# A change to a kernel

A Trainium2 kernel in Tile. Each change is traced through the code before it is run; then its result is given, and at the end why.

## The inputs

From the reference program:

~~~python
D_MODEL = 1024
BATCH = 1
SEQ = 1024
DEPTH = 2
GRID_W = 64
CTX_LEN = 256
N_MIXERS = 4
W_GROUP = D_MODEL // N_MIXERS
HEAD_DIM = 64
SHORT_CONV = 3
GDN_HEADS = W_GROUP // HEAD_DIM
GDN_CHUNK = 64
HY_BANDS = 16
HY_EMB = 2 * HY_BANDS + 1
HY_HIDDEN = 64
HY_FILTER_INIT = 0.005
HG_HEADS = W_GROUP // HEAD_DIM
HG_DK = HEAD_DIM
HG_CHUNK = 64
DA_HEADS = W_GROUP // HEAD_DIM
DA_DK = HEAD_DIM // 2
Q_BLOCK = 128
ROPE_THETA = 10000.0
D_FF = 4 * D_MODEL
EPS = 1e-6
GDN_COLS = 4 * W_GROUP + 4 * GDN_HEADS
HY_COLS = 3 * W_GROUP
HG_COLS = 5 * W_GROUP
DA_COLS = 3 * W_GROUP
GROUP_COLS = (GDN_COLS, HY_COLS, HG_COLS, DA_COLS)
P_IN = GDN_COLS + HY_COLS + HG_COLS + DA_COLS
kernel_name = 'hybrid_parallel_heads_flow_block'
~~~

The reference program's inputs, by name, type and shape:

~~~text
x: float32 [1, 1024, 1024]
c: float32 [1, 1024]
ctx: float32 [1, 256, 1024]
c_ctx: float32 [1024]
mod_w: float32 [2, 1024, 6144]
mod_b: float32 [2, 6144]
ln1_w: float32 [2, 1024]
ln2_w: float32 [2, 1024]
w_in: float32 [2, 1024, 3856]
gdn_conv_w: float32 [2, 3, 768]
gdn_a_log: float32 [2, 2, 4]
gdn_dt_bias: float32 [2, 2, 4]
gdn_norm_w: float32 [2, 64]
hy_conv_w: float32 [2, 3, 768]
hy_w1: float32 [2, 33, 64]
hy_b1: float32 [2, 64]
hy_f1: float32 [2, 64]
hy_w2: float32 [2, 64, 64]
hy_b2: float32 [2, 64]
hy_f2: float32 [2, 64]
hy_w3: float32 [2, 64, 1024]
hy_decay: float32 [2, 2, 256]
hy_bias: float32 [2, 2, 256]
hg_lb_raw: float32 [2, 256]
hg_norm_w: float32 [2, 64]
da_q_norm: float32 [2, 32]
da_k_norm: float32 [2, 32]
da_lam: float32 [2, 4, 32]
da_subln: float32 [2, 64]
w_out: float32 [2, 1024, 1024]
mlp_w1: float32 [2, 1024, 4096]
mlp_w2: float32 [2, 4096, 1024]
~~~

## The kernel

This version passes the check below. Parts that the changes do not touch are left out, as marked.

~~~python
import math
from contextlib import ExitStack
import numpy as np
import concourse.bass as bass
import concourse.tile as tile
from concourse import mybir
F32 = mybir.dt.float32
F32R = mybir.dt.float32r
U32 = mybir.dt.uint32
AF = mybir.ActivationFunctionType
ALU = mybir.AluOpType
AX = mybir.AxisListType
PSUM = bass.MemoryType.PSUM
DRAM = bass.MemoryType.DRAM
D = 1024
SEQ = 1024
CTX = 256
T = SEQ + CTX
DEPTH = 2
NT = T // 128
NLT = SEQ // 128
EPS = 1e-6
KT = D // 128
# ... lines 24 to 39 left out
TM = [("z", GDN0 + 768, 272), ("i", HG0 + 256, 256), ("v", DA0 + 512, 256), ("og", HG0 + 1024, 256)]
# ... lines 41 to 46 left out
def constants():
# ... lines 48 to 60 left out
    tri = [(p <= q), (p >= q)]
    strict = [(p > q), (p < q)]
    c["tri"] = np.stack([np.tile(a, (2, 1)) for a in tri], 1).reshape(128, 128)
# ... lines 64 to 88 left out
    for nm, n, R in (("l", SEQ, 4), ("c", CTX, 2)):
# ... lines 90 to 122 left out
def layouts(x, c, ctx, c_ctx, mod_w, mod_b, ln1_w, ln2_w, w_in, gdn_conv_w, gdn_a_log,
# ... lines 124 to 127 left out
    L = DEPTH
    def chan(a, n):
        return a.reshape(L, n, 128).transpose(0, 2, 1)
    o["xT"] = np.concatenate([x[0].T, ctx[0].T], axis=1).reshape(KT, 128, T)
    o["cv"] = np.stack([c[0], c_ctx], 1).reshape(KT, 128, 2).transpose(1, 0, 2)
    o["mod_w"] = mod_w.reshape(L, KT, 128, 48, 128).transpose(0, 3, 2, 1, 4)
    o["vec"] = np.concatenate([chan(mod_b, 48), chan(ln1_w, 8), chan(ln2_w, 8)], axis=2)
    cm = np.stack([w_in[:, :, CM_COL[n] + 128 * i:CM_COL[n] + 128 * i + 128] for n, i in CM], 1)
    o["w_cm"] = cm.reshape(L, len(CM), KT, 128, 128).transpose(0, 1, 3, 2, 4).reshape(L, len(CM), 128, 1024)
    tm = [w_in[:, :, a:a + w].reshape(L, KT, 128, w).transpose(0, 2, 1, 3).reshape(L, 128, KT * w) for _, a, w in TM]
    o["w_tm"] = np.concatenate(tm, axis=2)
    o["gcw"] = gdn_conv_w.reshape(L, 3, 6, 128).transpose(0, 3, 2, 1)
    o["ycw"] = hy_conv_w.reshape(L, 3, 6, 128).transpose(0, 3, 2, 1)
    o["gnw"] = np.broadcast_to(gdn_norm_w[:, None], (L, 128, 64))
    o["hnw"] = np.broadcast_to(hg_norm_w[:, None], (L, 128, 64))
    pcol = np.zeros((L, 128, 8), np.float32)
# ... lines 144 to 147 left out
    o["lam"] = np.broadcast_to(da_lam.reshape(L, 1, 128), (L, 128, 128))
    gp = np.zeros((L, 128, 16), np.float32)
    gp[:, :, :8] = gdn_a_log.reshape(L, 1, 8)
    gp[:, :, 8:] = gdn_dt_bias.reshape(L, 1, 8)
    o["gpar"] = gp
# ... lines 153 to 155 left out
    o["hyd"] = np.broadcast_to(hy_decay.reshape(L, 1, 512), (L, 128, 512))
    o["hysk"] = hy_bias.reshape(L, 4, 128).transpose(0, 2, 1)
    o["w_out"] = w_out.reshape(L, KT, 128, KT, 128).transpose(0, 3, 2, 1, 4).reshape(L, KT, 128, 1024)
    o["mlp_w1"] = mlp_w1.reshape(L, KT, 128, 32, 128).transpose(0, 3, 2, 1, 4).reshape(L, 32, 128, 1024)
    o["mlp_w2"] = mlp_w2.reshape(L, 8, 4, 128, KT, 128).transpose(0, 1, 4, 3, 2, 5).reshape(L, 8, KT, 128, 512)
    o["lbraw"] = hg_lb_raw.reshape(L, 2, 128).transpose(2, 0, 1)
    return {k: np.ascontiguousarray(v) for k, v in o.items()}
def run(g):
    for _ in g:
        pass
def weave(a, b, ratio):
    due = 0.0
    for w in a:
        yield w
        due += ratio * w
        while due > 0:
            n = next(b, None)
            if n is None:
                due = -1e9
            else:
                due -= n
                yield n
# ... lines 178 to 198 stand in the diff
        self.dbg, self.upto = dbg, upto
        self.done = set()
        self.pending = None
    def split(self, hi, lo, src, hi_eng=None, lo_eng=None):
        nc = self.nc
        (hi_eng or nc.scalar.copy)(hi, src)
        (lo_eng or nc.gpsimd).tensor_tensor(lo, src, hi.bitcast(F32), ALU.subtract)
    def mm3(self, ps, wh, wl, xh, xl, start, stop):
        nc = self.nc
        nc.tensor.matmul(ps, wh, xh, start=start, stop=False)
        nc.tensor.matmul(ps, wh, xl, start=False, stop=False)
        nc.tensor.matmul(ps, wl, xh, start=False, stop=stop)
    def weight(self, src, cols=1024, n=2):
# ... lines 212 to 214 left out
        for a in range(0, cols, c):
# ... lines 216 to 220 left out
            out.append((hi, lo))
        return out
    def big(self, name="pbig"):
        return self.ps.tile([128, 512], F32, tag="big", name=name, bufs=self.nbig) if self.nbig else self.m(name)
    def aux(self, name="paux"):
        return self.m(name)
    def setup(self, es):
        nc, tc = self.nc, self.tc
        self.cp = es.enter_context(tc.tile_pool(name="const", bufs=1))
        self.dp = es.enter_context(tc.tile_pool(name="scratch", bufs=1, space=DRAM))
        nc.scalar.preload_act_table_set("natural_log_exp_and_others")
        self.c = {}
        for k in ("ident", "bones64", "bones32", "ones32", "mean", "sel", "rperm", "tri", "btri", "bstrict", "half"):
            src = self.i["c_" + k]
            t = self.cp.tile(list(src.shape), F32, tag="c_" + k, name="c_" + k)
# ... lines 236 to 243 left out
    def silu_small(self, pool, y, x):
        nc = self.nc
        t = pool.tile(list(x.shape), F32, tag="sil", name="sil")
        nc.vector.tensor_scalar_max(t, x, -40.0)
        nc.scalar.activation(t, t, AF.Exp, scale=-1.0)
        nc.scalar.activation(t, t, AF.Ln, bias=1.0)
        nc.scalar.activation(t, t, AF.Exp, scale=-1.0)
# ... lines 251 to 267 left out
    def mods(self, l, ns, name, side, step=1):
        nc = self.nc
        M = self.Ms[l]
        with self.tc.tile_pool(name=name, bufs=2, side=side, reuse_waits="tile") as mp:
# ... lines 272 to 287 left out
            for n0 in ns[::step]:
# ... lines 289 to 298 left out
                if n0 % 4 == 0:
                    rows = mp.tile([128, 4, 128], F32, tag="modr", name="modr", bufs=1)
# ... lines 301 to 305 left out
    def norm_mod(self, pool, tmp, xs, A, B, toks, name):
        hh, hl = self.norm_tiles(pool, name)
# ... lines 308 to 310 left out
        return [[pool.tile([128, T], F32R, tag=f"{name}{x}{k}", name=f"{name}{x}{k}") for k in range(KT)] for x in "hl"]
    def norm(self, tmp, xs, A, B, toks, hh, hl):
        nc = self.nc
        for a, n in CHUNKS:
# ... lines 315 to 330 left out
            for k in range(KT):
                t = tmp.tile([128, 512], F32, tag="nt", name="t")[:, :n]
                nc.vector.scalar_tensor_tensor(t, xs[k][:, a:e], A[:, k, v:v + 1], r, ALU.mult, ALU.mult)
                nc.scalar.activation(hh[k][:, a:e], t, AF.Identity, bias=B[:, k, v:v + 1])
                nc.vector.scalar_tensor_tensor(hl[k][:, a:e], t, B[:, k, v:v + 1], hh[k][:, a:e].bitcast(F32), ALU.add, ALU.subtract)
                yield n / 512
    def scratch(self, l):
        S = self.S = {}
        for n in CM_COL:
            if n in ("hf", "hb"):
                S["k" + n] = self.dram(f"k{n}_{l}", [128, 2, T])
                S["l" + n] = self.dram(f"l{n}_{l}", [128, T // 64, 2, 2, 64])
            elif n in ("dq", "dk"):
                S[n] = self.dram(f"{n}_{l}", [2, 128, 2, T])
            elif n[0] != "g":
                S[n] = self.dram(f"{n}_{l}", [128, 2, T])
        g = self.dram(f"g_{l}", [128, 6, T])
        S["gk"], S["gv"], S["gq"] = [g[:, 2 * j:2 * j + 2] for j in range(3)]
        for n in list(S):
# ... lines 350 to 352 left out
        for n, a, w in TM:
            S[n] = self.dram(f"{n}_{l}", [128, NT, w])
        for k in range(KT):
            S["o", k] = self.dram(f"o{k}_{l}", [128, T])
    def project(self, l, tp, hh, hl, names):
        nc, S = self.nc, self.S
        full = l < DEPTH - 1
        units = []
        stops = []
        for name in names:
            if name is None:
                stops.append(len(units))
                continue
            off = 0
            for nm, _, w in TM:
                if nm == name:
                    src = self.i["w_tm"][l, :, 4 * off * 2:4 * off * 2 + 8 * w]
                    units.append((name, w, src, 8 * w, 4))
                off += w
            for mi, (nm, i) in enumerate(CM):
                if nm == name:
                    units.append((name, i, self.i["w_cm"][l, mi], 1024, 2))
        ws = [self.weight(*units[0][2:])]
# ... lines 376 to 382 stand in the diff
            if len(wt) == 4:
                yield from self.project_tok(l, tp, hh, hl, name, i, wt)
                continue
            toks = T if full or name in ("gk", "gv", "hf", "hb", "dk") else SEQ
            chunks = [(a, n) for a, n in CHUNKS if a < toks]
            u = tp.tile([128, T], F32, tag="u", name="u", bufs=2)
            for a, n in chunks:
                p = self.big("pproj")
                for k in range(KT):
                    wh, wl = wt[k // 4]
                    sl = slice(128 * (k % 4), 128 * (k % 4) + 128)
                    self.mm3(p[:, :n], wh[:, sl], wl[:, sl], hh[k][:, a:a + n], hl[k][:, a:a + n], k == 0, k == KT - 1)
                nc.scalar.copy(u[:, a:a + n], p[:, :n])
                yield n / 512
            self.flush()
            self.pending = lambda name=name, i=i, u=u, chunks=chunks: [
                getattr(self, "post_" + name[0])(l, tp, name, i, u, a, n) for a, n in chunks]
        self.flush()
# ... lines 401 to 404 left out
    def project_tok(self, l, tp, hh, hl, name, w, wt):
        nc, S = self.nc, self.S
        full = l < DEPTH - 1
        nt = NT if full or name in ("i", "v", "z") else NLT
        for t0 in range(0, nt, 2):
            t1 = t0 + 2
            out = tp.tile([128, T], F32, tag="u", name="tm", bufs=2)[:, :2 * w].rearrange("p (t c) -> p t c", t=2)
            c0 = 256 if (name == "z" and t0 >= NLT and not full) else 0
            for t in range(t0, t1):
                p = self.big("pproj")
                sl = slice(128 * t, 128 * t + 128)
                for k in range(KT):
# ... lines 417 to 419 left out
                    nc.tensor.matmul(p[:, :w - c0], hh[k][:, sl], wh[:, b + c0:b + w], start=first, stop=False)
                    nc.tensor.matmul(p[:, :w - c0], hl[k][:, sl], wh[:, b + c0:b + w], start=False, stop=False)
                    nc.tensor.matmul(p[:, :w - c0], hh[k][:, sl], wl[:, b + c0:b + w], start=False, stop=last)
                nc.scalar.copy(out[:, t - t0, c0:], p[:, :w - c0])
                yield 0.5
            self.flush()
            def post(t0=t0, t1=t1, out=out, c0=c0):
                if name in ("z", "og") and c0 == 0:
                    y = self.e(tp, 2).rearrange("p (t c) -> p t c", t=2)
                    self.silu(tp, y, out[:, :, :256])
                    yv = y.rearrange("p t (h e) -> p (t h) e", e=64)
                    nw = self.P["gnw" if name == "z" else "hnw"]
                    nc.vector.tensor_mul(yv, yv, nw.unsqueeze(1).to_broadcast([128, 8, 64]))
# ... lines 433 to 435 left out
                elif name != "og":
                    nc.sync.dma_start(S[name][:, t0:t1], out)
            self.pending = post
    def e(self, tp, i, n=512):
        return tp.tile([128, 512], F32, tag=f"e{i}", name=f"e{i}", bufs=2 if i < 3 else 1)[:, :n]
# ... lines 441 to 447 left out
        nc.scalar.activation(t, t, AF.Exp, scale=-1.0)
        nc.scalar.activation(t, t, AF.Ln, bias=1.0)
        nc.scalar.activation(t, t, AF.Exp, scale=-1.0)
# ... lines 451 to 474 left out
        nc.scalar.activation(r, r, AF.Exp, scale=-0.5)
# ... lines 476 to 491 left out
    def post_h(self, l, tp, name, i, u, a, n):
# ... lines 493 to 502 left out
        nc.scalar.activation(t, t, AF.Exp, scale=-1.0)
# ... lines 504 to 506 left out
        nc.scalar.activation(key, key, AF.Exp, scale=-1.0)
        ls = self.e(tp, 0, n)
# ... lines 509 to 524 left out
    def post_d(self, l, tp, name, i, u, a, n):
# ... lines 526 to 541 left out
        hl = tp.tile([128, 2, 512], F32R, tag="lf", name="dhl", bufs=1)
        self.split(hl[:, 0, :n], hl[:, 1, :n], y, lo_eng=nc.vector)
        nc.sync.dma_start(self.S[name, i][:, :, a:a + n].rearrange("x p t -> p x t"), hl[:, :, :n].bitcast(F32))
    def gdn(self, l):
        nc, tc, S = self.nc, self.tc, self.S
        full = l < DEPTH - 1
        NQ = NT if full else NLT
        es = ExitStack()
        def pool(name, bufs):
            return tc.tile_pool(name=f"{name}{l}", bufs=bufs, reuse_waits="tile")
        gp = es.enter_context(pool("gdn", 1))
        g = gp.tile([128, NT, 8], F32, tag="g", name="g")
        be = gp.tile([128, 2, NT, 8], F32, tag="be", name="be")
# ... lines 555 to 557 left out
        gls = gp.tile([128, 20, 2, 2], F32, tag="gls", name="gls")
        attn = self.dram(f"attn_{l}", [NT, 128, 512])
        kvd = self.dram(f"kvd_{l}", [NT, 128, 512])
        mtd = self.dram(f"mtd_{l}", [NT, 128, 512])
        ld = self.dram(f"ld_{l}", [128, 2, NT, 4, 64])
        nd = self.dram(f"nd_{l}", [128, NT, 4, 32])
        md = self.md
        S["ld"], S["nd"], S["md"], S["mtd"], S["kvd"], S["attn"] = ld, nd, md, mtd, kvd, attn
        tri = self.c["tri"].rearrange("p (d t) -> p d t", d=2)
        btri = self.c["btri"].rearrange("p (d t) -> p d t", d=2)
        bstrict = self.c["bstrict"].rearrange("p (d t) -> p d t", d=2)
        half = self.c["half"].rearrange("p (d t) -> p d t", d=2)
        gpar = self.P["gpar"]
        def at_block(t, d, b, cp, n0, n):
            row = 2 * NT * 256
            o0 = (64 * cp + 32 * b) * row + d * NT * 256 + 64 * n0 + 32 * b
            return bass.AP(t.tensor, t.offset + o0, [[64, n], [row, 32], [1, 32]])
        with pool("gda", 2) as tp:
            ab = tp.tile([128, NT, 16], F32, tag="ab", name="ab", bufs=1)
            nc.sync.dma_start(ab, S["z"][:, :, 256:])
            x = tp.tile([128, NT, 8], F32, tag="x", name="x", bufs=1)
            t = tp.tile([128, NT, 8], F32, tag="t", name="t", bufs=1)
            ea = tp.tile([128, 8], F32, tag="ea", name="ea", bufs=1)
            nc.scalar.activation(ea, gpar[:, 0:8], AF.Exp)
            nc.vector.tensor_add(x, ab[:, :, 0:8], gpar[:, 8:16].unsqueeze(1).to_broadcast([128, NT, 8]))
            nc.scalar.activation(t, x, AF.Abs)
            nc.scalar.activation(t, t, AF.Exp, scale=-1.0)
            nc.scalar.activation(t, t, AF.Ln, bias=1.0)
            nc.vector.scalar_tensor_tensor(t, x, 0.0, t, ALU.max, ALU.add)
            nc.vector.scalar_tensor_tensor(g, t, -1.0, ea.unsqueeze(1).to_broadcast([128, NT, 8]), ALU.mult, ALU.mult)
            nc.vector.tensor_scalar_max(t, ab[:, :, 8:16], -40.0)
            nc.scalar.activation(t, t, AF.Exp, scale=-1.0)
            nc.scalar.activation(t, t, AF.Ln, bias=1.0)
            nc.scalar.activation(be[:, :, :, 0:4], t.rearrange("p t (d h) -> p d t h", d=2), AF.Exp, scale=-1.0)
            pg = self.m("pg")
            for d in range(2):
                gd = g[:, :, 4 * d:4 * d + 4]
                nc.tensor.matmul(pg[:, 40 * d:40 * d + 40], btri[:, d], gd, start=True, stop=True)
                nc.tensor.matmul(pg[:, 80 + 40 * d:120 + 40 * d], bstrict[:, d], gd, start=True, stop=True)
                nc.tensor.matmul(pg[:, 160 + 80 * d:240 + 80 * d], half[:, d], g, start=True, stop=True)
            nc.scalar.activation(be[:, :, :, 4:8], pg[:, :80].rearrange("p (d t h) -> p d t h", d=2, h=4), AF.Exp)
            nc.scalar.activation(esuf.rearrange("p d t h -> p (d t h)"), pg[:, 80:160], AF.Exp)
            for hf in range(2):
                v = pg[:, 160 + 80 * hf:240 + 80 * hf].rearrange("p (td hp q) -> p td hp q", hp=2, q=2)
                for q in range(2):
                    nc.scalar.activation(egl[64 * q:64 * q + 64, hf].rearrange("p t d h -> p (t d) h"),
                                         v[64 * q:64 * q + 64, :, :, q], AF.Exp)
            steps = [(16 + i, 19 - i) for i in range(4)] + [(i, 15 - i) for i in range(16)]
            for cp in range(2):
                r = slice(64 * cp, 64 * cp + 64)
                for s0, t0, n in ((0, 8, 2), (4, 0, 8)):
                    sl = slice(s0 + cp, s0 + 2 * n, 2)
                    nc.gpsimd.tensor_copy(bes[r, sl], be[r, 0, t0:t0 + n])
                    nc.gpsimd.tensor_copy(gls[:, sl, 0], egl[:, cp, t0:t0 + n, 0])
                for si in range(1 - cp, 20, 2):
                    ti = steps[si][1] // 2
# ... lines 614 to 670 stand in the diff
            for cp in range(2):
                for b in range(2):
                    r = slice(64 * cp + 32 * b, 64 * cp + 32 * b + 32)
# ... lines 674 to 717 stand in the diff
                    MT = tp.tile([128, 2, 4, 64], F32, tag="MT", name="MT", bufs=3)
                    nc.sync.dma_start(MT, md[:, :, ti])
                    pv = self.m("pv")
                    for cp in range(2):
                        for d in range(2):
                            a, e = 64 * cp + 32 * d, 64 * cp + 32 * (1 - d)
                            for h in range(4):
                                nc.tensor.matmul(pv[e:e + 32, 32 * h:32 * h + 32], LT[a:a + 32, 4 * ti + h],
                                                 nat[a:a + 32, 4 * ti + h], start=True, stop=True)
# ... lines 727 to 734 left out
                                nc.tensor.matmul(pw[e:e + 32, 32 * h:32 * h + 32], vt[a:a + 32, 32 * h:32 * h + 32],
                                                 MT[a:a + 32, d, h, c0:c0 + 32], start=True, stop=True)
                    for cp in range(2):
                        for d in range(2):
                            e = 64 * cp + 32 * d
                            (nc.scalar.copy if d else nc.vector.tensor_copy)(
                                MT[e:e + 32, d, :, 32 * (1 - d):32 * (1 - d) + 32],
                                pw[e:e + 32, :128].rearrange("p (h c) -> p h c", h=4))
# ... lines 743 to 752 stand in the diff
        cache = {}
        def ready(ti, d):
            if (ti, d) in cache:
                return cache[ti, d]
            kv = st.tile([128, 512], F32, tag="kv", name="kv", bufs=4)
            nc.sync.dma_start(kv, kvd[ti])
            MT = st.tile([128, 256], F32, tag="MT", name="MT", bufs=5)
            nc.sync.dma_start(MT, mtd[ti, :, 256 * d:256 * d + 256])
            k4 = kv[:, 0:256].rearrange("p (h k) -> p h k", h=4)
            yk = st.tile([128, 4, 64], F32, tag="yk", name="yk")
            kg = st.tile([128, 4, 64], F32, tag="kg", name="kg", bufs=5)
            nc.gpsimd.tensor_tensor(yk, k4, be[:, d, ti, 4:8].unsqueeze(2).to_broadcast([128, 4, 64]), ALU.mult)
            nc.gpsimd.tensor_tensor(kg, k4, esuf[:, d, ti].unsqueeze(2).to_broadcast([128, 4, 64]), ALU.mult)
            pw = self.m2("pwT")
            for cp in range(2):
                r = slice(64 * cp, 64 * cp + 64)
                for h in range(4):
                    hp, q = h // 2, h % 2
                    nc.tensor.matmul(pw[64 * q:64 * q + 64, cp, 64 * hp:64 * hp + 64], yk[r, h], MT[r, 64 * h:64 * h + 64],
# ... lines 772 to 774 left out
            qT = at = None
            if ti < NQ:
                at = st.tile([128, 256], F32, tag="at", name="at", bufs=5)
                nc.sync.dma_start(at, attn[ti, :, 256 * d:256 * d + 256])
                qT = st.tile([128, 2, 128], F32, tag="qT", name="qT", bufs=5)
                nc.sync.dma_start(qT, S["gq"][:, :, 128 * ti:128 * ti + 128])
            cache[ti, d] = (kv, MT, kg, wT, qT, at)
            return cache[ti, d]
        for si, cs in enumerate(steps):
            S0, S1 = Sb[si % 2], Sb[1 - si % 2]
            want = full or si >= 4
            info = []
            for d in range(2):
                ti, cp = cs[d] // 2, cs[d] % 2
                info.append((d, ti, cp, slice(64 * cp, 64 * cp + 64), *ready(ti, d)))
            pvn = self.m("pvn")
            for d, ti, cp, r, kv, MT, kg, wT, qT, at in info:
                for h in range(4):
                    nc.tensor.matmul(pvn[r, 64 * h:64 * h + 64], MT[r, 64 * h:64 * h + 64],
                                     kv[r, 256 + 64 * h:320 + 64 * h], start=(h == 0), stop=False)
                for hp in range(2):
                    nc.tensor.matmul(pvn[r, 128 * hp:128 * hp + 128], wT[:, cp, 64 * hp:64 * hp + 64], S0[:, d, hp],
                                     start=False, stop=(hp == 1))
            vn = st.tile([128, 4, 64], F32, tag="vn", name="vn", bufs=3)
            nc.vector.tensor_tensor(vn, pvn[:, :256].rearrange("p (h v) -> p h v", h=4),
                                    bes[:, si, 0:4].unsqueeze(2).to_broadcast([128, 4, 64]), ALU.mult)
            if si < len(steps) - 1:
                pkv = self.m2("pkv")
                for d, ti, cp, r, kv, MT, kg, wT, qT, at in info:
                    for h in range(4):
                        hp, q = h // 2, h % 2
                        nc.tensor.matmul(pkv[64 * q:64 * q + 64, d, 64 * hp:64 * hp + 64], kg[r, h], vn[r, h],
# ... lines 807 to 843 left out
    def hgrn(self, l):
        nc, tc, S = self.nc, self.tc, self.S
        full = l < DEPTH - 1
        NQ = NT if full else NLT
        es = ExitStack()
        def pool(name, bufs):
            return tc.tile_pool(name=f"{name}{l}", bufs=bufs, reuse_waits="tile")
        gp = es.enter_context(pool("hg", 1))
# ... lines 852 to 856 left out
        Sb = [[gp.tile([128, 2, 128], F32, tag=f"S{d}{b}", name=f"S{d}{b}") for b in range(2)] for d in range(2)]
# ... lines 858 to 876 left out
    def hg_tile(self, l, tp, d, si, ti, want, lmat, msk, o, A, Sb, seen):
        nc, S = self.nc, self.S
        tk = slice(128 * ti, 128 * ti + 128)
        nm = "hf" if d == 0 else "hb"
# ... lines 881 to 892 left out
            nc.tensor.transpose(pl[:, 128 * ci:128 * ci + 128], lf[:, ci // 2, ci % 2], self.c["ident"])
        lfT = tp.tile([128, 4, 128], F32R, tag="lfT", name="lfT")
        nc.scalar.copy(lfT.rearrange("p c x -> p (c x)"), pl)
        X = tp.tile([128, 8, 2, 128], F32, tag="E", name="X")
# ... lines 897 to 918 left out
        pk = self.m("pkd")
        for i in range(2):
            nc.tensor.transpose(pk[:, 128 * i:128 * i + 128], X[:, 7, i], self.c["ident"])
        kd = tp.tile([128, 256], F32, tag="kd", name="kd")
        nc.scalar.copy(kd, pk[:, :256])
        if want:
            s0, t0 = (0, 32) if d == 0 else (32, 0)
            ps = self.m2("psc").rearrange("p b (i m t) -> p (b i) m t", i=2, t=32)
# ... lines 927 to 973 left out
        if want:
            if ti in seen:
                nc.vector.tensor_add(o[:, ti], o[:, ti], po[:, :256])
            else:
                nc.scalar.copy(o[:, ti], po[:, :256])
                seen.add(ti)
        yield 0.3
    def attn(self, l):
        nc, tc, S, P = self.nc, self.tc, self.S, self.P
        full = l < DEPTH - 1
        NQ = NT if full else NLT
        scale = 32 ** -0.5
        lam_init = 0.8 - 0.6 * math.exp(-0.3 * l)
        es = ExitStack()
        gp = es.enter_context(tc.tile_pool(name=f"da{l}", bufs=1, reuse_waits="tile"))
        tp = es.enter_context(tc.tile_pool(name=f"dat{l}", bufs=2, reuse_waits="tile"))
        lt = gp.tile([128, 2, 32], F32, tag="lt", name="lt")
        lp = P["lam"].rearrange("p (a b e) -> p a b e", a=2, b=2)
        nc.vector.tensor_mul(lt, lp[:, :, 0], lp[:, :, 1])
        le = gp.tile([128, 2], F32, tag="le", name="le")
        nc.vector.tensor_reduce(le, lt, AX.X, ALU.add)
        nc.scalar.activation(le, le, AF.Exp)
        nlam = gp.tile([128, 1], F32, tag="nlam", name="nlam")
        nc.vector.tensor_sub(nlam, le[:, 1:2], le[:, 0:1])
        nc.vector.tensor_scalar_add(nlam, nlam, -lam_init)
        sw = gp.tile([128, 1], F32, tag="sw", name="sw")
        nc.vector.tensor_scalar_mul(sw, P["pcol"][:, 2:3], -0.5 / 64 * (1.0 - lam_init))
        vt = gp.tile([128, NT, 256], F32, tag="vt", name="vt")
# ... lines 1002 to 1004 left out
        def load(i, b):
            first = (i, b) == heads[0]
            out = ops[i, b] = []
            for j in range(2):
                r = slice(64 * b + 32 * j, 64 * b + 32 * j + 32)
                for nm, n in (("q", 128 * NQ), ("k", T)):
                    t = tp.tile([128, T], F32R, tag=f"{nm}{j}", name=f"{nm}{j}")[:, :n]
                    raw = t.bitcast(F32)
                    src = S["d" + nm, i]
                    for x in range(2):
                        v = src[:, r, :n] if nm == "q" else src[x:x + 1, r, :n].to_broadcast([2, 32, n])
                        nc.sync.dma_start(raw[64 * x:64 * x + 64], v)
                    (nc.vector.tensor_copy if first and nm == "q" else nc.scalar.copy)(t, raw)
                    out.append(t)
        def scores(i, b, qi):
            Q, Kt = ops[i, b][0::2], ops[i, b][1::2]
            lat = qi < NLT
            k0 = 0 if lat else SEQ
            n = T - k0
            sl = slice(128 * qi, 128 * qi + 128)
            mx = tp.tile([128, 2, 5], F32, tag="mx", name="mx", bufs=3)
            sm = tp.tile([128, 2, 5], F32, tag="sm", name="sm", bufs=3)
            p = [tp.tile([128, T], F32, tag=f"p{j}", name=f"p{j}")[:, :n] for j in range(2)]
            cuts = list(range(k0, T, 512))
            for j in range(2):
# ... lines 1030 to 1036 stand in the diff
                if lat:
                    nc.vector.tensor_reduce(mx[:, j, 3:4], mx[:, j, :3], AX.X, ALU.max)
                nc.vector.tensor_scalar_mul(mx[:, j, 4:5], mx[:, j, 3:4] if lat else mx[:, j, 0:1], -scale)
                for x, c in enumerate(cuts):
                    nc.scalar.activation(p[j][:, c - k0:c - k0 + A[x].shape[1]], A[x], AF.Exp, scale=scale, bias=mx[:, j, 4:5],
                                         accum_out=sm[:, j, x:x + 1])
            return p, mx, sm, lat
        def weights(p, mx, sm, lat):
            st = sm[:, :, 0]
# ... lines 1046 to 1051 left out
            nc.vector.scalar_tensor_tensor(cc, st[:, 0:1], nlam, rs[:, 1:2], ALU.mult, ALU.mult)
            w = p[1]
            nc.vector.scalar_tensor_tensor(w, w, cc, p[0], ALU.mult, ALU.add)
            return w, rs
        def turn(w):
            nk = w.shape[1] // 128
            wT = tp.tile([128, NT, 128], F32, tag="wT", name="wT", bufs=3)
            for c in range(0, nk, 4):
                m = min(4, nk - c)
                pt = self.m("ptr")
                for x in range(m):
                    nc.tensor.transpose(pt[:, 128 * x:128 * x + 128], w[:, 128 * (c + x):128 * (c + x) + 128], self.c["ident"])
                dst = wT[:, c:c + m].rearrange("p c t -> p (c t)")
                nc.scalar.copy(dst, pt[:, :128 * m])
            return wT
        def values(i, b, oT, q0, pair):
            nk = NT if q0 < NLT else NT - NLT
            pav = self.m("pav")
            e0 = 128 * i + 64 * b
            for x in range(nk):
                for y in range(2):
                    nc.tensor.matmul(pav[64 * y:64 * y + 64, :128], vt[:, NT - nk + x, e0:e0 + 64], pair[y][0][:, x],
                                     start=(x == 0), stop=(x == nk - 1))
            rb = tp.tile([128, 2, 64], F32, tag="rb", name="rb")
            for y in range(2):
                nc.gpsimd.tensor_copy(rb[:, y], pair[y][1][:, 0:1].to_broadcast([128, 64]))
            pt = self.m("prb")
            nc.tensor.transpose(pt[:, :128], rb.rearrange("p b e -> p (b e)"), self.c["ident"])
            rT = tp.tile([128, 128], F32, tag="rT", name="rT")
            nc.scalar.copy(rT, pt[:, :128])
            nc.vector.tensor_mul(oT[:, 64 * q0:64 * q0 + 128], rT, pav[:, :128])
        def norm(i, b, oT):
            tn = 64 * NQ
            o = S["o", 6 + i][64 * b:64 * b + 64, :128 * NQ].rearrange("e (q y t) -> y e q t", y=2, t=128)
# ... lines 1086 to 1152 left out
    def filter_net(self):
# ... lines 1154 to 1156 left out
        with tc.tile_pool(name="filt", bufs=1, side="right", reuse_waits="tile") as fp, \
                tc.tile_pool(name="filtt", bufs=2, side="right", reuse_waits="tile") as tp:
# ... lines 1159 to 1180 left out
    def filters(self, l):
        nc, tc = self.nc, self.tc
        for nm in "lc"[:1 + (l < DEPTH - 1)]:
            a, R = (2, 4) if nm == "l" else (1, 2)
            self.KS[l, nm] = self.dram(f"ks{nm}{l}", [128, 2, a, R, 2, 256])
        with tc.tile_pool(name=f"flt{l}", bufs=1, side="right", reuse_waits="tile") as fp, \
                tc.tile_pool(name=f"fltt{l}", bufs=2, side="right", reuse_waits="tile") as tp:
# ... lines 1188 to 1193 left out
            for od in range(2):
# ... lines 1195 to 1199 left out
                dec = tp.tile([128, 256], F32, tag="dec", name="dec", bufs=1)
                nc.sync.dma_start(dec, self.i["hyd"][l][:, 256 * od:256 * od + 256])
                nc.scalar.activation(dec, dec, AF.Abs)
                for nm, t0, a, R in (("l", 0, 2, 4), ("c", 8, 1, 2)):
# ... lines 1204 to 1207 left out
                    for b in range(R):
# ... lines 1209 to 1218 left out
                        if b == 0:
                            p0 = self.m("pt0")
# ... lines 1221 to 1225 left out
                            X = tp.tile([128, 4, 256], F32, tag="X", name="X")
# ... lines 1227 to 1251 left out
    def hyena(self, l):
        nc, tc, S = self.nc, self.tc, self.S
        es = ExitStack()
        gp = es.enter_context(tc.tile_pool(name=f"hy{l}", bufs=1, side="right", reuse_waits="tile"))
# ... lines 1256 to 1258 left out
        for nm, tok0, n, a, R in (("c", SEQ, CTX, 1, 2), ("l", 0, SEQ, 2, 4)):
# ... lines 1260 to 1266 left out
            for od in range(2):
# ... lines 1268 to 1270 left out
                for ai in range(a):
                    for b0 in range(0, R, 2):
                        pt = self.m("put")
# ... lines 1274 to 1277 left out
                                nc.tensor.transpose(pt[:, c0:c0 + 128], src, self.c["ident"])
# ... lines 1279 to 1284 left out
                    X = gp.tile([128, 4, 2, 256], F32, tag="X", name="X")[:, :R]
# ... lines 1286 to 1353 left out
    def tail(self, l, xp):
        nc, tc, S = self.nc, self.tc, self.S
# ... lines 1356 to 1358 left out
        M = self.Ms[l]
        with ExitStack() as es:
            hp = es.enter_context(tc.tile_pool(name=f"th{l}", bufs=1, reuse_waits="tile"))
            self.wp = es.enter_context(tc.tile_pool(name=f"tw{l}", bufs=2, reuse_waits="tile"))
            tp = es.enter_context(tc.tile_pool(name=f"tt{l}", bufs=2, reuse_waits="tile"))
            self.ps = es.enter_context(tc.tile_pool(name=f"psT{l}", bufs=1, space=PSUM, reuse_waits="tile"))
# ... lines 1365 to 1398 left out
            with tc.tile_pool(name=f"tn{l}", bufs=2, reuse_waits="tile") as tmp:
                hh, hl = self.norm_mod(hp, tmp, x, M["A2"], M["B2"], toks, "")
            with tc.tile_pool(name=f"tf{l}", bufs=1, reuse_waits="tile") as fp:
# ... lines 1402 to 1423 left out
    def finish_tok(self, l, st, o, gate, kt0, nt):
        nc = self.nc
        for t0 in range(0, nt, 2):
            n = min(2, nt - t0)
            gt = st.tile([128, 2, 256], F32, tag="fg", name="fg", bufs=2)[:, :n]
# ... lines 1429 to 1440 left out
            pt = self.m("pfin")
# ... lines 1442 to 1449 left out
    def m(self, name):
        return self.ps.tile([128, 512], F32, tag="m", name=name, bufs=self.nm)
    def m2(self, name):
        return self.ps.tile([128, 2, 512], F32, tag="m2", name=name, bufs=1)
    def params(self, l):
        nc = self.nc
        P = self.P = {}
# ... lines 1457 to 1470 left out
        if l > 0:
# ... lines 1472 to 1486 left out
            nc.vector.tensor_scalar(lb["om"], lb["lb"], -1.0, 1.0, ALU.mult, ALU.add)
# ... lines 1488 to 1495 left out
    def run(self):
        nc, tc = self.nc, self.tc
        with ExitStack() as es:
            self.setup(es)
            self.mods_start()
            self.md = self.dram("md", [128, 2, NT, 4, 64])
            with tc.tile_pool(name="zero", bufs=1) as zp:
                z = zp.tile([128, 1024], F32, tag="z", name="z")
                nc.gpsimd.memset(z, 0.0)
                for i in range(5):
                    nc.sync.dma_start(self.md.rearrange("p d t h c -> p (d t h c)")[:, 1024 * i:1024 * i + 1024], z)
            self.X = [self.i["xT"][k] for k in range(KT)]
            xr = xs = None
            for l in range(DEPTH):
# ... lines 1510 to 1512 left out
                M = self.Ms[l]
                pool = lambda name, bufs=1, **k: tc.tile_pool(name=f"{name}{l}", bufs=bufs, reuse_waits="tile", **k)
                pa = ExitStack()
                self.ps = pa.enter_context(pool("psA", space=PSUM))
                self.nbig, self.nm = 2, 4
                with ExitStack() as ls:
                    with pool("x") as xp, pool("nt", 2) as tmp:
                        if l == 0:
                            net = self.filter_net()
                            next(net)
                            first = self.mods(0, range(16), "mods0", "left", 4)
                            next(first)
# ... lines 1525 to 1528 left out
                            mix(net, first)
                        hp = ls.enter_context(pool("h", side="right"))
                        hh, hl = self.norm_tiles(hp, "h")
                        if l == 0:
                            mix(self.norm(tmp, xs, M["A1"], M["B1"], T, hh, hl), self.filters(0))
                        else:
                            run(self.norm(tmp, xs, M["A1"], M["B1"], T, hh, hl))
                    if xr:
                        xr.close()
                    rs = ExitStack()
                    rs.push(ls.pop_all())
# ... lines 1540 to 1549 stand in the diff
                        if l == 0:
                            yield from self.mods(0, range(16, 48), "mods1", "right", 2)
                        else:
                            yield from self.filters(l)
                    mix(self.hgrn(l), rest())
                pa.close()
                if self.upto in ("gdn", "hg"):
                    return self.dump_scratch()
                def rest():
                    more = self.mods(1, range(16) if l == 0 else range(16, 48), f"mods{l + 2}", "right")
# ... lines 1560 to 1566 stand in the diff
                xr = ExitStack()
                xp = xr.enter_context(tc.tile_pool(name=f"tx{l}", bufs=1, reuse_waits="tile"))
                xs = self.tail(l, xp)
                if self.upto in ("out", f"layer{l}"):
                    xr.close()
                    return
            xr.close()
    def dump(self, key, f):
        if self.dbg and key in self.dbg:
            f(self.dbg[key])
    def dump_scratch(self):
        if self.dbg:
            for key, d in self.dbg.items():
                if key.startswith("S:"):
                    nm, ix = key[2:].split(",")
                    kk = (nm, int(ix)) if ix else nm
                    if kk in self.S and key not in self.done:
                        self.done.add(key)
                        self.nc.sync.dma_start(d, self.S[kk])
_OUT = ("yT", (KT, 128, SEQ))
def trace(tc, ins, outs, dbg=None, upto=None):
    k = K(tc, ins, outs, dbg, upto)
    k.run()
def kernel(**inputs):
    import concourse.bacc as _bacc
    from concourse.bass_utils import run_bass_kernel_spmd as _run
# ... lines 1593 to 1602 left out
~~~

## The check

Each version is built for the chip and then run in the instruction-level simulator with its race detector on. The run must end, and the outputs must be finite and agree with the reference within bounds. A version can fail by a data race, a semaphore race, a deadlock, NaN or inf, wrong values, a read of memory that it has not written, or a refusal by the build. The simulator fills memory that was never written with NaN and refuses most reads of bytes that still belong to an earlier tile. Tile gives a tile its slot at its first write; tiles of one tag take their slots in the order in which the code first writes them, while other ready work may be reordered; a deadlock over slots is found when the kernel is built.

## Change 1, to the kernel above

~~~diff
--- before.py
+++ after.py
@@ -178,21 +178,25 @@
     yield from b
 def part(g):
     for w in g:
-        if w < 0:
+        if w is None:
             return
         yield w
-def mix(lead, fill, ratio=1.0, drain=True):
-    due = 0.0
+def mix(lead, fill, ratio=1.0):
+    due, ahead = 0.0, 0
     for w in lead:
+        if w is None:
+            if not ahead:
+                run(part(fill))
+            ahead -= 1
+            continue
         due += ratio * w
         while due > 0:
-            n = next(fill, None)
+            n = next(fill, 1e9)
             if n is None:
-                due = -1e9
+                ahead += 1
             else:
                 due -= n
-    if drain:
-        run(fill)
+    run(fill)
 class K:
     def __init__(self, tc, ins, outs, dbg=None, upto=None):
         self.tc, self.nc, self.i, self.o = tc, tc.nc, ins, outs
@@ -376,7 +380,7 @@
         for ui, (name, i, *_) in enumerate(units):
             if ui in stops:
                 self.flush()
-                yield -1
+                yield None
             if ui + 1 < len(units):
                 ws.append(self.weight(*units[ui + 1][2:]))
             wt = ws[ui]
@@ -614,57 +618,99 @@
                     nc.gpsimd.tensor_copy(bes[r, si], be[r, 1, ti])
                     nc.gpsimd.tensor_copy(gls[:, si, 1], egl[:, cp, ti, 1])
             yield 0
+            def decays(ti):
+                gt = tp.tile([128, 2, 4, 64], F32, tag="gt", name="gt")
+                gv = g[:, ti].rearrange("p (d h) -> p d h", d=2).unsqueeze(3).to_broadcast([128, 2, 4, 64])
+                nc.gpsimd.tensor_tensor(gt, gv, tri.unsqueeze(2).to_broadcast([128, 2, 4, 64]), ALU.mult)
+                pd = self.m("pd")
+                for d in range(2):
+                    nc.tensor.matmul(pd[:, 256 * d:256 * d + 256], bstrict[:, d], gt[:, d], start=True, stop=True)
+                dec = tp.tile([128, 2, 4, 64], F32, tag="dec", name="dec")
+                nc.scalar.activation(dec.rearrange("p d h t -> p (d h t)"), pd, AF.Exp)
+                return dec
+            def products(out, kT, x, dec):
+                pk = self.m2("pk")
+                for h in range(4):
+                    hp, q = h // 2, h % 2
+                    r = slice(64 * q, 64 * q + 64)
+                    for cp in range(2):
+                        ro = slice(64 * cp, 64 * cp + 64)
+                        nc.tensor.matmul(pk[ro, q, 64 * hp:64 * hp + 64], kT[r, hp, ro], x[r, hp, ro], start=True, stop=True)
+                ov = out.rearrange("p d (hp q) t -> p d hp q t", q=2)
+                dv = dec.rearrange("p d (hp q) t -> p d hp q t", q=2)
+                for q in range(2):
+                    kk = pk[:, q, 0:128].rearrange("p (hp t) -> p hp t", hp=2).unsqueeze(1).to_broadcast([128, 2, 2, 64])
+                    nc.vector.tensor_tensor(ov[:, :, :, q], kk, dv[:, :, :, q], ALU.mult)
             for ti in [8, 9] + list(range(NLT)):
+                kT = tp.tile([128, 2, 128], F32, tag="kT", name="kT", bufs=3)
+                nc.sync.dma_start(kT, S["gk"][:, :, 128 * ti:128 * ti + 128])
+                db = decays(ti)
+                nc.gpsimd.tensor_tensor(db, db, be[:, :, ti, 0:4].unsqueeze(3).to_broadcast([128, 2, 4, 64]), ALU.mult)
+                L = tp.tile([128, 2, 4, 64], F32, tag="L", name="L")
+                products(L, kT, kT, db)
+                nc.sync.dma_start(ld[:, :, ti], L)
+                yield 0.5
+        def part2():
+            for ti in [8, 9, 0, 7, 1, 6, 2, 5, 3, 4]:
                 qk = ti < NQ
                 n = 6 if qk else 4
                 kvq = tp.tile([128, 6, 128], F32, tag="kvq", name="kvq")
                 nc.sync.dma_start(kvq[:, :n], S["g"][:, :n, 128 * ti:128 * ti + 128])
-                kT, vT, qT = kvq[:, 0:2], kvq[:, 2:4], kvq[:, 4:6]
                 pt = self.m("pt")
                 for i in range(4):
                     nc.tensor.transpose(pt[:, 128 * i:128 * i + 128], kvq[:, i], self.c["ident"])
                 kv = tp.tile([128, 512], F32, tag="kv", name="kv")
                 nc.scalar.copy(kv, pt)
                 nc.sync.dma_start(kvd[ti], kv)
-                gt = tp.tile([128, 2, 4, 64], F32, tag="gt", name="gt")
-                gv = g[:, ti].rearrange("p (d h) -> p d h", d=2).unsqueeze(3).to_broadcast([128, 2, 4, 64])
-                bv = be[:, :, ti, 0:4].unsqueeze(3).to_broadcast([128, 2, 4, 64])
-                tv = tri.unsqueeze(2).to_broadcast([128, 2, 4, 64])
-                nc.gpsimd.tensor_tensor(gt, gv, tv, ALU.mult)
-                pd = self.m("pd")
-                for d in range(2):
-                    nc.tensor.matmul(pd[:, 256 * d:256 * d + 256], bstrict[:, d], gt[:, d], start=True, stop=True)
-                dec = tp.tile([128, 2, 4, 64], F32, tag="dec", name="dec")
-                nc.scalar.activation(dec.rearrange("p d h t -> p (d h t)"), pd, AF.Exp)
-                db = tp.tile([128, 2, 4, 64], F32, tag="db", name="db", bufs=1)
-                nc.gpsimd.tensor_tensor(db, dec, bv, ALU.mult)
-                pk = self.m2("pk")
-                for h in range(4):
-                    hp, q = h // 2, h % 2
-                    r = slice(64 * q, 64 * q + 64)
-                    for cp in range(2):
-                        ro = slice(64 * cp, 64 * cp + 64)
-                        nc.tensor.matmul(pk[ro, q, 64 * hp:64 * hp + 64], kT[r, hp, ro], kT[r, hp, ro], start=True, stop=True)
-                        if qk:
-                            nc.tensor.matmul(pk[ro, q, 128 + 64 * hp:192 + 64 * hp], kT[r, hp, ro], qT[r, hp, ro],
-                                             start=True, stop=True)
-                L = tp.tile([128, 2, 4, 64], F32, tag="L", name="L")
-                Lv = L.rearrange("p d (hp q) t -> p d hp q t", q=2)
-                dbv = db.rearrange("p d (hp q) t -> p d hp q t", q=2)
-                for q in range(2):
-                    kk = pk[:, q, 0:128].rearrange("p (hp t) -> p hp t", hp=2).unsqueeze(1).to_broadcast([128, 2, 2, 64])
-                    nc.vector.tensor_tensor(Lv[:, :, :, q], kk, dbv[:, :, :, q], ALU.mult)
-                nc.sync.dma_start(ld[:, :, ti], L)
                 if qk:
-                    at = tp.tile([128, 2, 4, 64], F32, tag="at", name="at")
-                    nc.vector.tensor_tensor(dec, dec, tv, ALU.mult)
-                    atv = at.rearrange("p d (hp q) t -> p d hp q t", q=2)
-                    dcv = dec.rearrange("p d (hp q) t -> p d hp q t", q=2)
-                    for q in range(2):
-                        qq = pk[:, q, 128:256].rearrange("p (hp t) -> p hp t", hp=2).unsqueeze(1).to_broadcast([128, 2, 2, 64])
-                        nc.vector.tensor_tensor(atv[:, :, :, q], qq, dcv[:, :, :, q], ALU.mult)
+                    dec = decays(ti)
+                    nc.vector.tensor_tensor(dec, dec, tri.unsqueeze(2).to_broadcast([128, 2, 4, 64]), ALU.mult)
+                    at = tp.tile([128, 2, 4, 64], F32, tag="L", name="at")
+                    products(at, kvq[:, 0:2], kvq[:, 4:6], dec)
                     nc.sync.dma_start(attn[ti], at.rearrange("p d h t -> p (d h t)"))
-                yield 0.9
+                yield 0.5
+            sw = "p s t -> p t s"
+            f2 = lambda a: a.rearrange("p s t -> p (s t)")
+            def inverses():
+                sets = []
+                lp = ls.enter_context(pool("gdx", 1))
+                for k in range(3):
+                    N, X = [lp.tile([128, 32, 32], F32, tag=f"{nm}{k}", name=f"{nm}{k}") for nm in "NX"]
+                    np_ = 64 if k == 2 else 128
+                    rows = []
+                    for d in range(2) if k == 2 else (k,):
+                        for b in range(2):
+                            for cp in range(2):
+                                n0, n = (32, 8) if k == 2 else (0, 32)
+                                p0 = ((2 * d + b if k == 2 else b) * 2 + cp) * n
+                                rows.append((d, b, cp, n0, n, slice(p0, p0 + n)))
+                    for d, b, cp, n0, n, r in rows:
+                        nc.sync.dma_start((N if d else X)[r], at_block(ld, d, b, cp, n0, n))
+                    fw = slice(0, 32 if k == 2 else 128 if k == 0 else 0)
+                    if fw.stop:
+                        nc.scalar.copy(N[fw], X[fw].rearrange(sw))
+                    nc.vector.memset(X, 0.0)
+                    nc.vector.memset(f2(X)[:, ::33], 1.0)
+                    sets.append((N, X, np_, rows))
+                for j in range(31):
+                    n, m = 31 - j, j + 1
+                    for N, X, np_, _ in sets:
+                        tm = lp.tile([128, 256], F32, tag="tm", name="tm", bufs=3)[:np_, :n * m].rearrange("p (i c) -> p i c", i=n)
+                        nc.vector.tensor_tensor(tm, N[:np_, j + 1:, j:j + 1].to_broadcast([np_, n, m]),
+                                                X[:np_, j:j + 1, :m].to_broadcast([np_, n, m]), ALU.mult)
+                        nc.vector.tensor_tensor(X[:np_, j + 1:, :m], X[:np_, j + 1:, :m], tm, ALU.subtract)
+                    yield 0.2
+                for N, X, np_, rows in sets:
+                    nc.scalar.copy(N[:np_], X[:np_].rearrange(sw))
+                    for d, b, cp, n0, n, r in rows:
+                        nc.sync.dma_start(at_block(md, d, b, cp, n0, n), (X if d else N)[r])
+                        if b == d:
+                            o0 = (64 * cp + 32 * b) * NT * 128 + 32 * n0
+                            nc.sync.dma_start(bass.AP(nd.tensor, nd.offset + o0, [[32, n], [NT * 128, 32], [1, 32]]),
+                                              (N if d else X)[r])
+            yield None
+            with ExitStack() as ls:
+                yield from weave(inverses(), part2(), 0.8)
         with pool("gdl", 1) as lp:
             LT = lp.tile([128, NT * 4, 32], F32, tag="LT", name="LT")
             nat = lp.tile([128, NT * 4, 32], F32, tag="nat", name="nat")
@@ -674,44 +720,6 @@
                     row = 2 * NT * 256
                     o0 = (64 * cp + 32 * b) * row + b * NT * 256 + 32 * (1 - b)
                     nc.sync.dma_start(LT[r], bass.AP(ld.tensor, ld.offset + o0, [[row, 32], [64, 4 * NT], [1, 32]]))
-            sw = "p s t -> p t s"
-            f2 = lambda a: a.rearrange("p s t -> p (s t)")
-            with pool("gdx", 2) as tp:
-                for k in (2, 0, 1):
-                    N, X, XT = [tp.tile([128, 32, 32], F32, tag=nm, name=nm) for nm in ("N", "X", "XT")]
-                    np_ = 64 if k == 2 else 128
-                    rows = []
-                    for d in range(2) if k == 2 else (k,):
-                        for b in range(2):
-                            for cp in range(2):
-                                n0, n = (32, 8) if k == 2 else (0, 32)
-                                p0 = ((2 * d + b if k == 2 else b) * 2 + cp) * n
-                                rows.append((d, b, cp, n0, n, slice(p0, p0 + n)))
-                    for d, b, cp, n0, n, r in rows:
-                        nc.sync.dma_start((N if d else XT)[r], at_block(ld, d, b, cp, n0, n))
-                    fw = slice(0, 32 if k == 2 else 128 if k == 0 else 0)
-                    eng = nc.gpsimd if k == 2 else nc.vector
-                    cp_ = nc.gpsimd.tensor_copy if k == 2 else nc.scalar.copy
-                    if fw.stop:
-                        cp_(N[fw], XT[fw].rearrange(sw))
-                    eng.memset(X, 0.0)
-                    eng.memset(f2(X)[:, ::33], 1.0)
-                    for j in range(31):
-                        n, m = 31 - j, j + 1
-                        tm = tp.tile([128, 256], F32, tag="tm", name="tm")[:np_, :n * m].rearrange("p (i c) -> p i c", i=n)
-                        eng.tensor_tensor(tm, N[:np_, j + 1:, j:j + 1].to_broadcast([np_, n, m]),
-                                          X[:np_, j:j + 1, :m].to_broadcast([np_, n, m]), ALU.mult)
-                        eng.tensor_tensor(X[:np_, j + 1:, :m], X[:np_, j + 1:, :m], tm, ALU.subtract)
-                        if j % 4 == 3:
-                            yield 0.9
-                    cp_(XT[:np_], X[:np_].rearrange(sw))
-                    for d, b, cp, n0, n, r in rows:
-                        nc.sync.dma_start(at_block(md, d, b, cp, n0, n), (X if d else XT)[r])
-                        if b == d:
-                            o0 = (64 * cp + 32 * b) * NT * 128 + 32 * n0
-                            nc.sync.dma_start(bass.AP(nd.tensor, nd.offset + o0, [[32, n], [NT * 128, 32], [1, 32]]),
-                                              (XT if d else X)[r])
-                    yield 0.9
             nc.sync.dma_start(nat, nd.rearrange("p t h c -> p (t h) c"))
             with pool("gdm", 2) as tp:
                 for ti in [8, 9, 0, 7, 1, 6, 2, 5, 3, 4]:
@@ -743,10 +751,11 @@
                     nc.sync.dma_start(mtd[ti], MT.rearrange("p d h t -> p (d h t)"))
                     yield 0.5
         ss = ExitStack()
+        rp = es.enter_context(pool("gdo", 1))
         st = ss.enter_context(pool("gdns", 2))
-        o = gp.tile([128, NT, 256], F32, tag="o", name="o")
-        Sb = [gp.tile([128, 2, 2, 128], F32, tag=f"Sb{i}", name=f"Sb{i}") for i in range(2)]
-        Sg = gp.tile([128, 2, 2, 64], F32, tag="Sg", name="Sg")
+        o = rp.tile([128, NT, 256], F32, tag="o", name="o")
+        Sb = [rp.tile([128, 2, 2, 128], F32, tag=f"Sb{i}", name=f"Sb{i}") for i in range(2)]
+        Sg = rp.tile([128, 2, 2, 64], F32, tag="Sg", name="Sg")
         for s_ in Sb:
             nc.gpsimd.memset(s_, 0.0)
         nc.gpsimd.memset(Sg, 0.0)
@@ -1030,7 +1039,7 @@
                 A = []
                 for x, c in enumerate(cuts):
                     e = min(c + 512, T)
-                    A.append(self.ps.tile([128, 512], F32, tag="s", name="psc", bufs=5)[:, :e - c])
+                    A.append(self.ps.tile([128, 512], F32, tag="s", name="psc", bufs=6)[:, :e - c])
                     nc.tensor.matmul(A[x], Q[j][:, sl], Kt[j][:, c:e], start=True, stop=True)
                 for x in range(len(cuts)):
                     nc.vector.tensor_reduce(mx[:, j, x:x + 1], A[x], AX.X, ALU.max)
@@ -1540,10 +1549,14 @@
                     self.wp = rs.enter_context(pool("w", side="right"))
                     tp = rs.enter_context(pool("proj", side="right"))
                     self.nw, self.lo_eng = 5, nc.vector
-                    project = self.project(l, tp, hh, hl, ["z", "gk", "gv", "gq", None, "i", "hf", "hb", "hq", "og", "yv", "y1", "y2",
+                    project = self.project(l, tp, hh, hl, ["z", "gk", None, "gv", "gq", None, "i", "hf", "hb", "hq", "og", "yv", "y1", "y2",
                                                            None, "dk", "dq", "v"])
                     run(part(project))
-                    mix(self.gdn(l), part(project))
+                    def most():
+                        yield from part(project)
+                        yield None
+                        yield from part(project)
+                    mix(self.gdn(l), most())
                     def rest():
                         yield from project
                         rs.close()
@@ -1560,7 +1573,7 @@
                     next(more)
                     yield from weave(self.hyena(l), more, RM[l])
                 with pool("psD", space=PSUM) as self.ps:
-                    self.nbig, self.nm = 0, 3
+                    self.nbig, self.nm = 0, 2
                     mix(self.attn(l), rest(), RD[l])
                 if self.upto in ("da", "hy"):
                     return self.dump_scratch()
~~~

### Trace

1. Hunks in order.
- `part`/`mix`: stop marker -1 becomes None; `mix` gains `ahead` and always drains.
- `project`: yields None at a stop.
- `gdn`, pool "gda": new `decays` (gt, dec, PSUM "m") and `products` (PSUM "m2"); loop 1 loads `kT` (bufs=3) from `S["gk"]` and writes `ld`. New `part2` writes `kvd`, `attn`; `at` shares tag "L"; tag "db" goes. New `inverses` in pool "gdx" (N0..2, X0..2, tm), woven with `part2`.
- Old "gdx" block under "gdl" removed.
- `o`, `Sb`, `Sg` move to new pool "gdo".
- `attn`: tag "s" bufs 5 to 6.
- `run`: extra None after "gk"; generator `most`; psD `nm` 3 to 2.

2. The nesting of `def part2():`. In the diff it stands at 8 spaces, while `for ti in [8, 9] + list(range(NLT)):` stands at 12. Read literally, the `with pool("gda", 2) as tp:` block ends after loop 1, and `part2`'s body runs from `for ti in [8, 9, 0, 7, ...]` at 12 spaces through `sw`, `f2`, `def inverses()`, `yield None` and `with ExitStack() as ls: yield from weave(inverses(), part2(), 0.8)`, all at 12 spaces. The next line at 8 spaces is the context line `with pool("gdl", 1) as lp:`.

3. Is the column count consistent? Added lines carry "+" and then the code. `+            def decays(ti):` has 12 spaces, `+        def part2():` has 8, `+            sw = ...` has 12, `+            yield None` has 12. The context line for the part2 loop body, `qk = ti < NQ`, has 16 and is unchanged, which fits a `for` at 12 under a `def` at 8. Had `part2` been nested inside the gda block at 12, its loop would be at 16 and the body at 20, and the diff would show those lines changed. So `part2` is defined at the level of `gdn`'s body, and the only call of `part2()` lies inside its own body. `gdn` itself never calls it.

4. Consequence for tracing. `gdn` does: gda block with loop 1 (10 trips, ti = 8, 9, 0..7, each `nc.sync.dma_start(ld[:, :, ti], L)`), defines `part2`, then enters "gdl". Never traced: the writes to `kvd[ti]`, `attn[ti]`, the block writes into `md`, all writes to `nd`, and the marker `yield None`. No Python error arises, since an uncalled generator is legal and `gdn` is still a generator.

5. `mix` without the lead marker. `run(part(project))` traces "z" and "gk" and stops at the first None (units: z is 0, gk 1 and 2, stops at 3). Lead yields 0, then 0.5 ten times; fill supplies gv, gq weights, and its None only raises `ahead` to 1 with `due` unchanged, so the loop calls `next` again. On exhaustion `n = 1e9` drives `due` negative. No comparison with None occurs, and the loop ends. The `self.flush()` before `yield None` traces gk's last post before `kT` is loaded from `S["gk"]`, so that read has its writer; lines 350 to 352 and `post_g` are left out.

6. Loop 1 itself. `db = decays(ti)` is `dec`, scaled in place by GpSimd in SBUF, a legal operand. `products` writes `pk[ro, q, 64*hp:...]`: h=0 gives row tile 0, bank q=0; h=1 row tile 64, bank q=1; different row tiles go to different banks as before. `kk` is the single PSUM input of the vector op. `ld` comes out equal to the old values, written for all ten ti.

7. First reads in "gdl". `LT[r]` loads from `ld`: all ti, d written in step 6. Next comes the context line `nc.sync.dma_start(nat, nd.rearrange("p t h c -> p (t h) c"))`. `nd = self.dram(f"nd_{l}", [128, NT, 4, 32])` is a fresh scratch tensor. Its writer in the old code was the `if b == d:` DMA in the removed block; the new copy sits in `inverses`, which is never run. Is `nd` cleared elsewhere? `run` zeroes only `self.md` (five DMAs of `z`); nothing printed touches `nd`. So this DMA reads 128 × 10 × 4 × 32 floats never written. Lines 674 to 717 are in the diff, so no writer hides between; `self.dram` is left out.

8. What the read yields. The simulator fills unwritten memory with NaN, so `nat` is all NaN unless the read is refused. First gdm trip, ti = 8: `matmul(pv[e:e+32, 32h:...], LT[a:a+32, 32+h], nat[a:a+32, 32+h])` gives NaN in `pv`, on to `pw`, `MT` and `mtd[8]`. In the scan, `ready` loads `kv` from `kvd[ti]`, also unwritten, and `at` from `attn[ti]`; `pvn`, `vn` and `o` become NaN and reach the output projection. Either way the run fails; the first event is the unwritten read of `nd`, and its visible trace is NaN.

9. Could the build stop first? Whether Tile refuses a read of a DRAM pool tile with no writer: the Trainium skill does not say. `S["gq"]` in `ready`: the fill has consumed 5.0 of weight in loop 1 and 5.0 more in gdm; gv and gq are four units of 2.5 each (1280/512) in layer 0, total 10. The last post of gq is flushed at the stop, traced when `next` reaches the None. After lead total 10.0, `due` is 0 and the last chunk has been taken, but the None has not, so gq unit 1's post is still pending when `ready` is first traced. That is a second unwritten read, later than `nd`.

10. Pools. "gdo" enters on `es` before "gdns" on `ss`; `ss` would close first, a stack order. "gda" loses kvq, kv, db, at and gains kT at 3 × 1 KiB: it shrinks. "gdx" is never opened.

11. psD banks: "s" 6 + "m" 2 = 8 banks of 2 KiB, equal to the old 5 + 3; the Trainium skill, "PSUM — Partial Sum Buffer", gives eight per partition. In `values`, `pav` and `prb` are live together: two slots. `pav` waits for the vector multiply that needs `rT` from `prb`, which takes the second slot once `ptr` is copied out. A woven `hyena` or `mods` tile of tag "m" held across a yield could need a third slot; those lines are left out, and no verdict rests on them.

12. Weighing. Certain on every schedule: `part2` is never invoked, so `nd`, `kvd` and `attn` have no writer, and `nat` is loaded from unwritten DRAM. The read comes first; memory never written is filled with NaN, so the fault may surface as NaN at the first matmul. A slot deadlock with `nm` = 2 is only possible. The forecast is a failure, met first at the load of `nat` from `nd`, a read of memory never written.

Verdict before the run: it reads memory that it has not written, or goes out of bounds (chance of passing: 4 in 100).

### Result

The version produced NaN or inf.

~~~text
NonfiniteError: nd_0_1856 has 163840 nan elements, 100%
~~~

## Trying a fix

Step 7 names the read behind the message: `nd` of layer 0, 128 × 10 × 4 × 32 = 163840 floats, all NaN. Step 4 gives its reason: the `weave` call sits inside the uncalled `part2`. A repair must end `part2` before `sw` and open a pool as `tp` for both generators.

~~~diff
--- before.py
+++ after.py
@@ -670,4 +670,5 @@
                     nc.sync.dma_start(attn[ti], at.rearrange("p d h t -> p (d h t)"))
                 yield 0.5
+        with pool("gdb", 2) as tp:
             sw = "p s t -> p t s"
             f2 = lambda a: a.rearrange("p s t -> p (s t)")
~~~

The new block ends `part2`, so `gdn` reaches its marker and the weave: gv and gq are flushed, and `nd`, `md`, `kvd` and `attn` gain writers. `decays` sees the rebound `tp`. The new pool takes 22 KiB and `gdx` 27; the old `gdl` phase took 36 plus the 15 now moved to `gdo`, so space should suffice. The main risk is a second fault in code now traced for the first time. Chance of passing: 84 in 100.

The patched version passed the check.

The run confirms that the patch cures the fault; it was not run on a chip. The change stays whole, though "gda" closes before `part2`. "A repair must ... open a pool as `tp`" is too strong: nesting `part2` in "gda" leaves that `tp` open. Nor is `tp` for both generators: only `part2` uses it, while `inverses` takes its tiles from its own pool "gdx" as `lp`. `md` did not gain its first writer, since `run` already zeroes `self.md`; it gained its block writes. `ahead -= 1` can leave -1 in `mix`, unmended and harmless with `gdn`'s single marker.

## Why change 1 failed

The rule comes from the code and the message: a scratch tensor needs a traced writer before its read, a generator that nothing calls traces no instruction, and in the simulator an unwritten float32 scratch tensor in DRAM, such as `nd`, reads as NaN. Before the change the "gdx" block under "gdl" wrote `nd` just before the load of `nat`.

A chip would be harmed too: the code never computes the inverses, so `nat` would hold stale DRAM contents.

The trace in hindsight. Steps 2 to 4 found the uncalled `part2`, and step 7 the read. The verdict named the right read but the wrong kind of failure: it forecast a read of unwritten memory, and the run reported NaN, as the fill rule in steps 8 and 12 implies.

The result settles step 9's doubt: the build did not refuse the read. Step 12 allowed NaN "at the first matmul"; the message names `nd` itself.

Step 9's pending `gq` post is not shown by the run and rests on left-out `CHUNKS` and `CM`. On its own count the step also names the wrong unit: `project` is suspended at the last chunk's `yield`, before `self.flush()`, so the pending post is that of `gq` unit 0 and neither `gq` post is traced yet. Nor would that load be the second unwritten read: `ready` loads `kvd[ti]` and `attn[ti]`, which have no writer either, before `S["gq"]`. In the patched version, `gdn`'s `yield None` ensures the fill has reached that stop first. Step 5's unit indices also rest on `CM`. The slot doubt of step 11 is closed for the build, since the patched version keeps two "m" slots.

To carry over. When a change splits kernel code into nested generators, count the indentation of each new `def` and find a call of it outside its own body. Then confirm that each scratch DRAM tensor read afterwards still has a writer that is traced.
